# Expert weight streaming: gate/up and down weights merged into one DRAM array, ring slots laid out in load order, chunks of the steady loop loaded in pairs

A Trainium2 kernel in raw Bass, reviewed for correctness before it was run.

## The reference

~~~python
import math
import jax
import jax.numpy as jnp
from jax import lax
import numpy as np
D_MODEL = 1024
BATCH = 1
SEQ = 256
DEPTH = 1
D_MIX = D_MODEL
CONV_WIDTH = D_MIX // 2
CONV_GROUPS = 8
CONV_K = 3
GLA_WIDTH = D_MIX - CONV_WIDTH
GLA_HEADS = 4
GLA_DV = GLA_WIDTH // GLA_HEADS
GLA_DK = GLA_DV // 2
GLA_RANK = 16
GLA_NORMALIZER = 16.0
GLA_CHUNK = 64
N_EXPERTS = 32
TOP_K = 4
D_FF = D_MODEL
SWIGLU_LIMIT = 7.0
SWIGLU_ALPHA = 1.702
MOE_BLOCK = 256
RMS_EPS = 1e-5
D_IN = 3 * CONV_WIDTH + 2 * GLA_HEADS * GLA_DK + 2 * GLA_WIDTH + GLA_RANK
kernel_name = "hybrid_conv_gla_moe_block"
def rmsnorm(x, g):
    xf = x.astype(jnp.float32)
    y = xf * lax.rsqrt(jnp.mean(xf * xf, axis=-1, keepdims=True) + RMS_EPS)
    return (y * g.astype(jnp.float32)).astype(x.dtype)
def gla_chunked(q, k, v, log_a):
    bsz, nh, s, dk = q.shape
    dv = v.shape[-1]
    n = s // GLA_CHUNK
    q = q.reshape(bsz, nh, n, GLA_CHUNK, dk)
    k = k.reshape(bsz, nh, n, GLA_CHUNK, dk)
    v = v.reshape(bsz, nh, n, GLA_CHUNK, dv)
    b = jnp.cumsum(log_a.reshape(bsz, nh, n, GLA_CHUNK, dk), axis=3)
    b_last = b[..., -1:, :]
    q_dec = q * jnp.exp(b)
    k_dec = k * jnp.exp(-b)
    mask = jnp.tril(jnp.ones((GLA_CHUNK, GLA_CHUNK), dtype=bool))
    scores = jnp.where(mask, jnp.einsum('bhncd,bhnjd->bhncj', q_dec, k_dec), 0.0)
    o_intra = jnp.einsum('bhncj,bhnjv->bhncv', scores, v)
    kv = jnp.einsum('bhncd,bhncv->bhndv', k * jnp.exp(b_last - b), v)
    decay = jnp.exp(b_last[..., 0, :])
    def step(state, inp):
        dec, kv_n = inp
        return dec[..., None] * state + kv_n, state
    init = jnp.zeros((bsz, nh, dk, dv), q.dtype)
    _, s_before = lax.scan(step, init, (jnp.moveaxis(decay, 2, 0), jnp.moveaxis(kv, 2, 0)))
    s_before = jnp.moveaxis(s_before, 0, 2)
    o_inter = jnp.einsum('bhncd,bhndv->bhncv', q_dec, s_before)
    return (o_intra + o_inter).reshape(bsz, nh, s, dv)
def hybrid_mixer(h, w_in, conv_w, w_gk_up, b_gk_up, gla_norm_g, w_out):
    bsz, s, _ = h.shape
    sizes = [CONV_WIDTH, CONV_WIDTH, CONV_WIDTH, GLA_HEADS * GLA_DK, GLA_HEADS * GLA_DK,
             GLA_WIDTH, GLA_WIDTH, GLA_RANK]
    splits = [int(v) for v in np.cumsum(sizes)[:-1]]
    proj = h @ w_in
    u_h, gate_b, gate_c, q, k, v, g_out, gk_low = jnp.split(proj, splits, axis=-1)
    u = gate_c * u_h
    u_pad = jnp.pad(u, ((0, 0), (CONV_K - 1, 0), (0, 0)))
    conv = conv_w[0] * u_pad[:, 0:s]
    for i in range(1, CONV_K):
        conv = conv + conv_w[i] * u_pad[:, i:i + s]
    y_conv = gate_b * conv
    gk = gk_low @ w_gk_up + b_gk_up
    log_a = jax.nn.log_sigmoid(gk.astype(jnp.float32)) / GLA_NORMALIZER
    def heads(t, d):
        return t.astype(jnp.float32).reshape(bsz, s, GLA_HEADS, d).transpose(0, 2, 1, 3)
    o = gla_chunked(heads(q, GLA_DK) * (GLA_DK ** -0.5), heads(k, GLA_DK),
                    heads(v, GLA_DV), heads(log_a, GLA_DK))
    o = rmsnorm(o, gla_norm_g)
    o = o.transpose(0, 2, 1, 3).reshape(bsz, s, GLA_WIDTH).astype(h.dtype)
    y_gla = o * jax.nn.silu(g_out)
    return jnp.concatenate([y_conv, y_gla], axis=-1) @ w_out
def moe(h, w_router, b_router, w_gate_up, b_gate_up, w_down, b_down):
    bsz, s, d = h.shape
    t = bsz * s
    xf = h.reshape(t, d)
    logits = (xf @ w_router + b_router).astype(jnp.float32)
    top_v, top_i = lax.top_k(logits, TOP_K)
    gates = jax.nn.softmax(top_v, axis=-1).astype(h.dtype)
    tk = t * TOP_K
    e_flat = top_i.reshape(tk).astype(jnp.int32)
    tok_flat = jnp.repeat(jnp.arange(t, dtype=jnp.int32), TOP_K)
    gate_flat = gates.reshape(tk)
    counts = jnp.zeros((N_EXPERTS,), jnp.int32).at[e_flat].add(1)
    padded = ((counts + MOE_BLOCK - 1) // MOE_BLOCK) * MOE_BLOCK
    pad_end = jnp.cumsum(padded)
    pad_start = pad_end - padded
    grp_start = jnp.cumsum(counts) - counts
    order = jnp.argsort(e_flat, stable=True)
    e_sorted = e_flat[order]
    dest = pad_start[e_sorted] + (jnp.arange(tk, dtype=jnp.int32) - grp_start[e_sorted])
    n_rows = (-(-tk // MOE_BLOCK)) * MOE_BLOCK + N_EXPERTS * MOE_BLOCK
    n_blocks = n_rows // MOE_BLOCK
    row_tok = jnp.full((n_rows,), t, jnp.int32).at[dest].set(tok_flat[order])
    row_gate = jnp.zeros((n_rows,), h.dtype).at[dest].set(gate_flat[order])
    block_expert = jnp.minimum(
        jnp.searchsorted(pad_end, jnp.arange(n_blocks, dtype=jnp.int32) * MOE_BLOCK, side='right'),
        N_EXPERTS - 1).astype(jnp.int32)
    x_pad = jnp.concatenate([xf, jnp.zeros((1, d), xf.dtype)], axis=0)
    x_blocks = x_pad[row_tok].reshape(n_blocks, MOE_BLOCK, d)
    def expert_block(args):
        xb, eid = args
        gu = xb @ w_gate_up[eid] + b_gate_up[eid]
        gate = jnp.minimum(gu[:, :D_FF], SWIGLU_LIMIT)
        up = jnp.clip(gu[:, D_FF:], -SWIGLU_LIMIT, SWIGLU_LIMIT)
        glu = gate * jax.nn.sigmoid(gate * SWIGLU_ALPHA)
        return ((up + 1.0) * glu) @ w_down[eid] + b_down[eid]
    out = lax.map(expert_block, (x_blocks, block_expert)).reshape(n_rows, d)
    y = jnp.zeros((t + 1, d), h.dtype).at[row_tok].add(out * row_gate[:, None])[:t]
    return y.reshape(bsz, s, d)
def setup_inputs(seed: int = 0) -> dict:
    key = jax.random.key(seed)
    ks = jax.random.split(key, 17)
    f32 = jnp.float32
    def nrm(k, shape, scale):
        return jax.random.normal(k, shape, f32) * scale
    return {
        "x": nrm(ks[0], (BATCH, SEQ, D_MODEL), 1.0),
        "norm_mix_g": 1.0 + nrm(ks[1], (DEPTH, D_MODEL), 0.02),
        "w_in": nrm(ks[2], (DEPTH, D_MODEL, D_IN), D_MODEL ** -0.5),
        "conv_w": nrm(ks[3], (DEPTH, CONV_K, CONV_WIDTH), CONV_K ** -0.5),
        "w_gk_up": nrm(ks[4], (DEPTH, GLA_RANK, GLA_HEADS * GLA_DK), GLA_RANK ** -0.5),
        "b_gk_up": nrm(ks[5], (DEPTH, GLA_HEADS * GLA_DK), 0.1),
        "gla_norm_g": 1.0 + nrm(ks[6], (DEPTH, GLA_DV), 0.02),
        "w_out": nrm(ks[7], (DEPTH, D_MIX, D_MODEL), D_MIX ** -0.5),
        "norm_ffn_g": 1.0 + nrm(ks[8], (DEPTH, D_MODEL), 0.02),
        "w_router": nrm(ks[9], (DEPTH, D_MODEL, N_EXPERTS), D_MODEL ** -0.5),
        "b_router": nrm(ks[10], (DEPTH, N_EXPERTS), 0.01),
        "w_gate_up": nrm(ks[11], (DEPTH, N_EXPERTS, D_MODEL, 2 * D_FF), D_MODEL ** -0.5),
        "b_gate_up": nrm(ks[12], (DEPTH, N_EXPERTS, 2 * D_FF), 0.02),
        "w_down": nrm(ks[13], (DEPTH, N_EXPERTS, D_FF, D_MODEL), D_FF ** -0.5),
        "b_down": nrm(ks[14], (DEPTH, N_EXPERTS, D_MODEL), 0.02),
        "norm_final_g": 1.0 + nrm(ks[15], (D_MODEL,), 0.02),
    }
def reference(x, norm_mix_g, w_in, conv_w, w_gk_up, b_gk_up, gla_norm_g, w_out,
              norm_ffn_g, w_router, b_router, w_gate_up, b_gate_up, w_down, b_down,
              norm_final_g):
    for l in range(DEPTH):
        h = rmsnorm(x, norm_mix_g[l])
        x = x + hybrid_mixer(h, w_in[l], conv_w[l], w_gk_up[l], b_gk_up[l],
                             gla_norm_g[l], w_out[l])
        h = rmsnorm(x, norm_ffn_g[l])
        x = x + moe(h, w_router[l], b_router[l], w_gate_up[l], b_gate_up[l],
                    w_down[l], b_down[l])
    return rmsnorm(x, norm_final_g)
_drawn_inputs = setup_inputs
def setup_inputs(seed=0):
    import zlib
    import numpy as np
    out = dict(_drawn_inputs(seed))
    spreads = {}
    factors = {'gla_norm_g': 3.248,
     'b_router': 2.917,
     'b_gate_up': 6.225,
     'b_down': 7.204,
     'norm_final_g': 2.868}
    for name, (base, spread) in spreads.items():
        noise = np.random.default_rng([zlib.crc32(name.encode()), seed]).standard_normal(out[name].shape)
        drawn = base * np.exp(spread * noise) if base else spread * noise
        out[name] = jnp.asarray(drawn.astype(out[name].dtype))
    for name, factor in factors.items():
        out[name] = (out[name] * factor).astype(out[name].dtype)
    return out
~~~

## The kernel before

This version passed the check below.

Parts that the change does not touch are left out, as marked.

~~~python
import numpy as np
import concourse.bass as bass
from concourse import mybir
from contextlib import ExitStack
P = 128
D = 1024
T = 256
TT = T // P
KT = D // P
CONV = 512
CT = CONV // P
TAPS = 3
HEADS = 4
DK = 64
DV = 128
PAIRS = HEADS // 2
CH = 64
NCH = T // CH
RANK = 16
QUAD = 32
NORMALIZER = 16.0
E = 32
TOP = 4
F = 1024
LIMIT = 7.0
ALPHA = 1.702
EPS = 1e-5
SLOTS = 64
BLOCKS = T // SLOTS
EXTRA = T * TOP // SLOTS
TABLE = E + 2 * EXTRA
SPLITS = P // E
assert SPLITS == 4
COL_BGK, COL_GLA, COL_CONV, COL_FFN, COL_MIX = 0, 2, 3, 3 + TAPS * CT, 3 + TAPS * CT + KT
NCOLS = COL_MIX + KT
CHUNK = 4096
SLOT_BYTES = 4 * CHUNK
RING = 12
BIG = 3.0e38
MIX_CHUNKS = 8
MIX_SLOTS = 6
QK, VV, GG, UU, CC, BB, WO = range(7)
ITEM_CHUNKS = 6
HALF = 512
FREE = 11
ORDER = (FREE, 2, 3, 4, 5, 6, 7, 8, 9, 0, 1, 10)
IN_PARTS = {10: 2, 12: 4, 13: 2, 14: 2, 15: 2, 16: 2, 17: 2}
QUARTER = 256
BY_K = CHUNK // KT
HALVES = (0, 4 * BY_K, 8 * BY_K)
PIECES = {(E - 1, 3): HALVES, (E - 2, 4): HALVES, (E - 2, 5): HALVES,
          (E - 1, 4): (0, 2 * BY_K, 4 * BY_K, 8 * BY_K), (E - 1, 5): (0, 2 * BY_K, 6 * BY_K, 8 * BY_K)}
LAST = (E - 1) * ITEM_CHUNKS
SPARE = [ORDER[(LAST + ITEM_CHUNKS + j) % RING] for j in range(RING - ITEM_CHUNKS)]
DMA_SCRATCH = 1024
LOW = DMA_SCRATCH + 544
KEPT = 31168
assert LOW + KEPT + RING * SLOT_BYTES <= 229344
def mix_slot(m):
    return m % MIX_SLOTS
def load_order():
    order = [(it, j) for it in range(E - 2) for j in range(ITEM_CHUNKS)]
    order += [(it, j) for it in (E - 2, E - 1) for j in range(4)]
    return order + [(it, j) for it in (E - 2, E - 1) for j in range(4, ITEM_CHUNKS)]
LOAD_ORDER = load_order()
PLACE_IN_ORDER = {item_chunk: g for g, item_chunk in enumerate(LOAD_ORDER)}
def place_in_order(it, j):
    return PLACE_IN_ORDER[it, j] if isinstance(it, int) else LAST + j
LOOP_FROM, LOOP_TO = 4, E - 2
LOADS_FROM = 4
ROWS_FROM = 0
assert LOOP_FROM % 2 == 0 and LOADS_FROM % 2 == 0 and (LOOP_TO - LOOP_FROM) % 2 == 0 and RING == 2 * ITEM_CHUNKS
assert ROWS_FROM + 2 * TT <= LOOP_FROM
class InLoop:
    def __init__(self, first, odd):
        self.first, self.odd = first, odd
def number(it):
    return it.first + it.odd if isinstance(it, InLoop) else it
def expert_slot(it, j):
    if isinstance(it, InLoop):
        return ORDER[place_in_order(LOOP_FROM + it.odd, j) % RING]
    return ORDER[place_in_order(it, j) % RING]
def loads_by_chunk():
    slots = [1, 2, 1, 1, 1, 1, 0, 0, 0, 0, 0, 0]
    made = []
    for g in range(E * ITEM_CHUNKS):
        slots[ORDER[g % RING]] += 0 if LOAD_ORDER[g] in PIECES else IN_PARTS.get(g, 1)
        made.append(slots[ORDER[g % RING]])
    return made
LOADS = loads_by_chunk()
def expert_loaded(it, j):
    if isinstance(it, int):
        return 16 * LOADS[place_in_order(it, j)]
    if isinstance(it, InLoop):
        return it.first * 8 + (16 * LOADS[place_in_order(LOOP_FROM + it.odd, j)] - 8 * LOOP_FROM)
    return (it + (LOADS[LAST + j] - (E - 1))) * 16
def used_after(it, j):
    if isinstance(it, int):
        return MIX_CHUNKS + place_in_order(it, j) + 1
    return it * ITEM_CHUNKS + (MIX_CHUNKS + j + 1)
def build(nc, x, x_cols, cols_in, w_in, w_gk_down, w_gk_up, w_out, w_router, b_router, w_gate_up, b_gate_up, w_down, w_down_last, b_down, norm_final_g, out):
    f32 = mybir.dt.float32
    f32r = mybir.dt.float32r
    i32 = mybir.dt.int32
    ALU = mybir.AluOpType
    ACT = mybir.ActivationFunctionType
    AX = mybir.AxisListType
    ds = bass.ds
    x_v = x[0].rearrange("(t p) d -> p t d", p=P)
    out_v = out[0].rearrange("(t p) d -> p t d", p=P)
    ctx = ExitStack()
    with ctx:
        def sem(name):
            return ctx.enter_context(nc.semaphore(name))
        def at(name, shape, offset, dt=f32):
            return nc.alloc_sbuf_tensor_at(name, shape, dt, offset=LOW + offset)
        def row(names, offset, limit):
            made = []
            for name, shape, dt in names:
                made.append(at(name, shape, offset, dt))
                offset += -(-4 * int(np.prod(shape[1:])) // 32) * 32
            assert offset <= limit, (names[0][0], offset, limit)
            return made
        def slot_at(i):
            return KEPT + i * SLOT_BYTES
        ring = [at(f"ring{i}", [P, CHUNK], slot_at(i)) for i in range(RING)]
        xs = at("x_sb", [P, TT, D], 0)
        y_t = at("y_t", [P, KT, T], 8192)
        gu_sb, x_t, p_row, p_gate = row((("gu_sb", [P, 2, HALF], f32), ("x_t", [P, KT, SLOTS], f32),
                                         ("p_row", [P, TT, SLOTS], f32), ("p_gate", [P, TT, P], f32)), 8192, 16384)
        x_row = at("x_row", [P, HALF], 8192)
        z = at("z", [P, HALF], 8192 + 2048)
        gates4 = at("gates4", [P, TT, SPLITS, E], 8192 + 2048)
        act, gu_b = row((("act", [P, F // P, SLOTS], f32), ("gu_b", [P, 2, 4, SLOTS], f32)), 16384, 20480)
        (p_t, bdn, gates_t, bias_t, ident, ones, before, slot1, gates, rank1, chosen, table,
         cols, ss, ss3, rest, root, var, lnv, rstd, tmp2, eps_c, one_c, n_items, cnt, more, block_c, boff_c, exp_c, place, extra1,
         hot, n_f, lmax, four, ngt, ssh) = row((
             ("p_t", [P, T], f32), ("bdn", [P, HALF], f32), ("gates_t", [P, TT, P], f32),
             ("bias_t", [P, 2, F // P, E], f32), ("ident", [P, P], f32),
             ("ones", [P, P], f32), ("before", [P, P], f32), ("slot1", [P, P], f32), ("gates", [P, TT, E], f32),
             ("rank1", [P, TT, E], f32), ("chosen", [P, TT, E], f32), ("table", [1, 2 * TABLE], i32),
             ("cols", [P, NCOLS], f32), ("ss", [P, TT], f32),
             ("ss3", [P, 3], f32), ("rest", [P, 2], f32), ("root", [P, TT], f32), ("var", [P, TT], f32), ("lnv", [P, TT], f32), ("rstd", [P, TT], f32), ("tmp2", [P, TT], f32),
             ("eps_c", [P, 1], f32), ("one_c", [P, 1], f32), ("n_items", [1, 2], i32), ("cnt", [E, 1], f32),
             ("more", [E, BLOCKS - 1], f32), ("block_c", [E, BLOCKS - 1], f32), ("boff_c", [E, BLOCKS - 1], f32),
             ("exp_c", [E, 1], f32), ("place", [E, BLOCKS - 1], f32), ("extra1", [E, EXTRA], f32),
             ("hot", [E, BLOCKS - 1, EXTRA], f32), ("n_f", [1, BLOCKS - 1], f32),
             ("lmax", [P, TT, 8], f32), ("four", [P, TT, 8], f32), ("ngt", [P, TT], f32), ("ssh", [P, 2, TT], f32)), 20480, KEPT)
        before_at = 20480 + 4 * 1024 + 2048 + 2 * 512
        table_at = before_at + 2 * 512 + 3 * 256
        g8 = at("g8", [KT, P], before_at)
        table_f = at("table_f", [1, 2 * TABLE], table_at)
        br_bc, lg, left, ex = row((
            ("br_bc", [P, E], f32), ("lg", [P, TT, E], f32), ("left", [P, TT, E], f32),
            ("ex", [P, TT, E], f32)), 18432, 20480)
        gk, la, lb, e_neg, e_rem, k_rem, reset, wgk, gkl = row((
            ("gk", [P, PAIRS, T], f32), ("la", [P, PAIRS, T], f32), ("lb", [P, PAIRS, T], f32),
            ("e_neg", [P, PAIRS, T], f32), ("e_rem", [P, PAIRS, T], f32), ("k_rem", [P, PAIRS, T], f32),
            ("reset", [P, PAIRS * NCH, CH], f32), ("wgk", [P, KT, QUAD], f32), ("gkl", [P, T], f32)),
            slot_at(6), slot_at(7))
        qk, k_dec, q_dec, e_pos, k_row, wgu, bc2 = row((
            ("qk", [P, 2, PAIRS, T], f32), ("k_dec", [P, PAIRS, 2, T], f32), ("q_dec", [P, PAIRS, T], f32),
            ("e_pos", [P, PAIRS, T], f32), ("k_row", [P, TT, PAIRS * P], f32), ("wgu", [P, PAIRS, P], f32), ("bc2", [P, T], f32)),
            slot_at(7), slot_at(8))
        o_r = qk[:, :, :, :].rearrange("p a b t -> p (a b) t")
        o_sq = k_dec[:, :, :, :].rearrange("p a b t -> p (a b) t")
        v_row, state, sc = row((
            ("v_row", [P, TT, HEADS * DV], f32), ("state", [P, NCH - 1, PAIRS, 2, DV], f32),
            ("sc", [P, TT, HEADS, P], f32)), slot_at(8), slot_at(9))
        g_t, sil, conv, u_t = row((
            ("g_t", [P, HEADS, T], f32), ("sil", [P, HEADS, T], f32), ("conv", [P, CT, T], f32),
            ("u_t", [P, CT, T], f32)), slot_at(9), slot_at(10))
        junk = at("junk", [P, D], slot_at(9))
        diag = at("diag", [P, TT, P], slot_at(9) + 2 * 4096)
        h_t, u_pad, wr, wr_g, bc, parts_sb, ident4 = row((
            ("h_t", [P, KT, T], f32), ("u_pad", [P, CT, T + TAPS - 1], f32), ("wr", [P, KT, E], f32),
            ("wr_g", [P, KT, E], f32), ("bc", [P, T], f32), ("parts_sb", [P, P], f32),
            ("ident4", [P, E], f32)), slot_at(10), slot_at(11))
        y_out = at("y_out", [P, TT, D], slot_at(SPARE[0]))
        g_bc = at("g_bc", [P, D], slot_at(SPARE[0]) + 8192)
        slot1x = at("slot1x", [P, BLOCKS, P], slot_at(SPARE[0]) + 12288)
        act_last = at("act_last", [P, F // P, SLOTS], slot_at(SPARE[0]) + 14336)
        x_t_last = at("x_t_last", [P, KT, SLOTS], slot_at(SPARE[1]))
        p_t_last = at("p_t_last", [P, T], slot_at(SPARE[1]) + 2048)
        ACT_END = 768
        DVE_OUT = ((0, 0, HALF), (0, HALF, D), (1, ACT_END, D))
        def act_of(it):
            return act_last if isinstance(it, int) and it == E - 1 else act
        def x_t_of(it):
            return x_t_last if isinstance(it, int) and it == E - 1 else x_t
        def p_t_of(it):
            return p_t_last if isinstance(it, int) and it == E - 1 else p_t
        bank = [ctx.enter_context(nc.psum_tensor(f"bank{i}", [P, 512], f32)) for i in range(4)]
        y2 = [ctx.enter_context(nc.psum_tensor(f"y{t}", [P, 2, HALF], f32)) for t in range(TT)]
# ... lines 195 to 305 left out
        PROJ = [(QK, 0), (QK, 1), ("gk", 0), (VV, 0), (VV, 1), (GG, 0), (GG, 1),
                (UU, 0), (UU, 1), (CC, 0), (CC, 1), (BB, 0), (BB, 1)]
        OUT_BANK = (5, 6, 1, 2, 7)
        TURN_BANK = ((0, 3), (0, 6))
# ... lines 310 to 313 left out
        def weights(it, j):
            return ring[expert_slot(it, j)][:, :].rearrange("p (k a n) -> p k a n", k=4, a=2)
        block = ctx.enter_context(nc.Block())
        @block.sync
        def _(sp):
            def load_qk(i, m0, m1):
                c = slice(m0 * KT * P, m1 * KT * P)
                sp.dma_start(ring[mix_slot(QK)][:, c], w_in[QK][:, c]).then_inc(s_qk[i], 16)
            def load_x_cols(i):
                r = slice(i * KT // 2, (i + 1) * KT // 2)
                sp.dma_start(h_t[:, r, :], x_cols.rearrange("p (k t) -> p k t", k=KT)[:, r, :]).then_inc(s_xc[i], 16)
            load_x_cols(0)
            load_qk(0, 0, 1)
            load_x_cols(1)
            load_qk(1, 1, 2)
            sp.dma_start(wgk[:, :, :], w_gk_down.rearrange("p (k r) -> p k r", k=KT)).then_inc(s_small, 16)
            sp.dma_start(wgu[:, :, :], w_gk_up.rearrange("r (a p) -> r a p", p=P)).then_inc(s_small, 16)
            load_qk(2, 2, 4)
            for t in range(TT):
                sp.dma_start(xs[:, t, :], x_v[:, t, :]).then_inc(s_x[t], 16)
            for c in range(1, MIX_CHUNKS):
                if c == MIX_SLOTS:
                    sp.dma_start(ring[FREE][:, :], w_gate_up[0, 0]).then_inc(s_slot[FREE], 16)
                if c >= MIX_SLOTS:
                    sp.wait_ge(s_used, c - MIX_SLOTS + 1)
                src = w_in[c] if c < WO else w_out[c - WO]
                sp.dma_start(ring[mix_slot(c)][:, :], src).then_inc(s_slot[mix_slot(c)], 16)
            def load(it, j, e, c=slice(0, CHUNK)):
                if isinstance(e, int):
                    src = w_gate_up[e, j][:, c] if j < 4 else w_down[e, j - 4][:, c]
                else:
                    src = (w_gate_up[ds(e, 1), j] if j < 4 else w_down[ds(e, 1), j - 4]).rearrange("e p n -> p (e n)")
                sp.dma_start(ring[expert_slot(it, j)][:, c], src).then_inc(s_slot[expert_slot(it, j)], 16)
            def load_loop():
                with sp.Fori(LOADS_FROM, LOOP_TO, 2) as first:
                    for odd in range(2):
                        for j in range(ITEM_CHUNKS):
                            sp.wait_ge(s_used, first * ITEM_CHUNKS + (odd * ITEM_CHUNKS + j + MIX_CHUNKS - RING + 1))
                            load(InLoop(first, odd), j, first + odd)
            for g, (it, j) in enumerate(LOAD_ORDER):
                if it in range(LOADS_FROM, LOOP_TO):
                    if g == LOADS_FROM * ITEM_CHUNKS:
                        load_loop()
                    continue
                if g > 0:
                    if g < 5:
                        sp.wait_ge(s_used, 2 + g)
                    elif g == 5:
                        sp.wait_ge(s_dec, 3)
                        sp.wait_ge(s_ex, 3)
                        sp.wait_ge(s_kt, 1)
# ... lines 365 to 373 left out
                    elif g == 9:
                        sp.wait_ge(s_used, WO + 1)
                    elif g == 10:
                        sp.wait_ge(s_op, 4)
                    elif g == 11:
                        sp.wait_ge(s_lg, 2)
                    elif g not in IN_PARTS:
                        sp.wait_ge(s_used, MIX_CHUNKS + g - RING + 1)
                    if g in IN_PARTS:
                        parts = IN_PARTS[g]
                        for p in range(parts):
                            if g == 10:
                                if p == 1:
                                    sp.wait_ge(s_used, MIX_CHUNKS)
                            elif p == parts - 1:
                                sp.wait_ge(s_used, MIX_CHUNKS + g - RING + 1)
                            elif g == RING:
                                sp.wait_ge(s_quarter, p + 1)
                            else:
                                sp.wait_ge(s_half, g - RING)
                            load(it, j, it, slice(p * CHUNK // parts, (p + 1) * CHUNK // parts))
                    elif (it, j) in PIECES:
                        ends = PIECES[it, j]
                        for p in range(len(ends) - 1):
                            c = slice(ends[p], ends[p + 1])
                            src = w_gate_up[it, j][:, c] if j < 4 else w_down_last[j - 4][:, c] if it == E - 1 else w_down[it, j - 4][:, c]
                            sp.dma_start(ring[expert_slot(it, j)][:, c], src).then_inc(s_piece[it, j][p], 16)
                    else:
                        load(it, j, it)
            sp.wait_ge(s_items, 1)
            n = sp.value_load(n_items[0:1, 0:1], min_val=E, max_val=E + EXTRA)
            with sp.If(n > E):
                with sp.Fori(E, n) as it:
                    sp.wait_ge(s_table, 1)
                    e = sp.value_load(table[0:1, ds(it, 1)], min_val=0, max_val=E - 1)
                    for j in range(ITEM_CHUNKS):
                        sp.wait_ge(s_used, it * ITEM_CHUNKS + (MIX_CHUNKS + j + 1 - ITEM_CHUNKS))
                        load(it, j, e)
            for i, (t, c0, c1) in enumerate(DVE_OUT):
                sp.wait_ge(s_fin, i + 1)
                sp.dma_start(out_v[:, t, c0:c1], y_out[:, t, c0:c1]).then_inc(s_out, 16)
            sp.wait_ge(s_out, 16 * (len(DVE_OUT) + 1))
        @block.gpsimd
        def _(pool):
# ... lines 418 to 450 left out
            for t in range(TT):
                pool.affine_select(out=sc[:, t, :, :], in_=sc[:, t, :, :], compare_op=ALU.is_ge, fill=0.0,
                                   base=0, pattern=[[0, HEADS], [1, P]], channel_multiplier=-1).then_inc(s_mask, 1)
            pool.wait_ge(s_used, MIX_CHUNKS + LAST + ITEM_CHUNKS - RING + 1)
            pool.iota(slot1x[:, :, :], pattern=[[SLOTS, BLOCKS], [0, 2], [1, SLOTS]], base=1,
                      channel_multiplier=0, allow_small_or_imprecise_dtypes=True).then_inc(s_slot1x, 1)
        @block.scalar
        def _(act_e):
            act_e.preload_act_table_set("natural_log_exp_and_others")
            act_e.dma_start(cols[:, :], cols_in).then_inc(s_cols, 16)
            act_e.wait_ge(s_const, 1)
            def square_sum(t, junk):
# ... lines 463 to 474 left out
            for t in range(TT):
                act_e.wait_ge(s_ss, t + 1)
                rsqrt(t, ss[:, t:t + 1], eps_c[:, 0:1])
            act_e.dma_start(wr[:, :, :], w_router.rearrange("p (k n) -> p k n", k=KT)).then_inc(s_late, 16)
            act_e.dma_start(br_bc[:, :], b_router.partition_broadcast(P)[:, 0, :]).then_inc(s_late, 16)
            act_e.dma_start(bias_t[:, :, :, :], b_gate_up.rearrange("p (a f e) -> p a f e", a=2, f=F // P)).then_inc(s_bias, 16)
            for i in range(SPLITS):
                c = slice(i % 2 * HALF, (i % 2 + 1) * HALF)
                act_e.dma_start(bdn[i * E:(i + 1) * E, :], b_down[0][:, c]).then_inc(s_bias, 16)
            def keep_v(n):
                i = PROJ[n][1]
# ... lines 486 to 548 left out
            def keep_gate_up(it, h):
                act_e.wait_ge(s_used, used_after(it, 2 * h + 1))
                act_e.copy(gu_sb[:, h, :], bank[h][:, :]).then_inc(s_guk, 1)
            def sigmoid(it, h):
# ... lines 553 to 582 left out
            def squares(h, t, done, junk):
                c = slice(h * QUARTER, (h + 1) * QUARTER)
                act_e.activation(junk, y2[t][:, :, c], ACT.Square,
                                 accum_out=ssh[:, h, t:t + 1]).then_inc(done, 1)
            def last_item():
# ... lines 588 to 593 left out
                squares(0, 1, s_sq, x_t[:, :, :])
                act_e.wait_ge(s_dn, E)
                act_e.copy(z[:, QUARTER:HALF], bank[0][:, 0:QUARTER]).then_inc(s_z, 1)
            for it in range(LOOP_FROM):
                evacuate(it, it + 1)
            act_e.wait_ge(s_pref, 1)
            act_e.dma_start(g8[:, :], norm_final_g.rearrange("(k p) -> k p", p=P)).then_inc(s_gfin, 16)
            act_e.wait_ge(s_items, 1)
            n = act_e.value_load(n_items[0:1, 0:1], min_val=E, max_val=E + EXTRA)
            with act_e.Fori(LOOP_FROM, LOOP_TO) as it:
                evacuate(it, it + 1)
            evacuate_last_two()
            with act_e.If(n > E):
                act_e.preload_act_table_set("sigmoid_and_others")
                with act_e.Fori(E, n) as it:
                    keep_gathered(it)
                    evacuate(it, None)
                    act_e.wait_ge(s_y, it * 4 + 4)
                act_e.preload_act_table_set("natural_log_exp_and_others")
# ... lines 613 to 630 left out
        def _(dve):
# ... lines 632 to 637 left out
            def rstd_of(t, total, plus):
                c = slice(t, t + 1)
                dve.tensor_scalar(var[:, c], total, -0.5 / D, plus, ALU.mult, ALU.add).then_inc(s_rstd, 1)
                dve.wait_ge(s_rs, made[0] // 3 + 1)
                dve.wait_ge(s_rstd, made[0] + 1)
                dve.scalar_tensor_tensor(out=tmp2[:, c], in0=root[:, c], scalar=root[:, c], in1=var[:, c],
                                         op0=ALU.mult, op1=ALU.mult).then_inc(s_rstd, 1)
                dve.wait_ge(s_rstd, made[0] + 2)
                dve.scalar_tensor_tensor(out=rstd[:, c], in0=tmp2[:, c], scalar=1.5, in1=root[:, c],
                                         op0=ALU.add, op1=ALU.mult).then_inc(s_rstd, 1)
                dve.wait_ge(s_rstd, made[0] + 3)
                made[0] += 3
            dve.wait_ge(s_cols, 16)
# ... lines 651 to 666 left out
            def keep_scaled(n):
# ... lines 668 to 672 left out
                dst = qk[:, i, :, :] if what == QK else {GG: g_t, UU: u_t}[what][:, 2 * i:2 * i + 2, :]
                dve.tensor_tensor(dst, two_tiles(n), twice(bc2 if what == UU else bc), ALU.mult).then_inc(s_pkd, 1)
            for n in range(3):
                keep_scaled(n)
# ... lines 677 to 704 left out
            def keep_scores(b):
                dve.wait_ge(s_sc, b + 1)
                src = bank[5 + b][:, :].rearrange("p (a t c) -> p t a c", a=PAIRS, t=TT)
                for c in range(2):
                    r = slice(CH * c, CH * (c + 1))
                    dve.tensor_copy(sc[r, :, b:HEADS:2, r], src[r, :, :, r]).then_inc(s_sck, 1)
            for n in range(NCH - 1):
                dve.wait_ge(s_kv, n + 1)
# ... lines 713 to 763 left out
            dve.tensor_tensor(wr_g[:, :, :], wr[:, :, :],
                              cols[:, COL_FFN:COL_FFN + KT].rearrange("p (k a) -> p k a", a=1).broadcast_to([P, KT, E]),
                              ALU.mult).then_inc(s_wr, 1)
            dve.tensor_reduce(ident4[:, :], ident[:, :].rearrange("p (c e) -> p e c", c=SPLITS), AX.X, ALU.add).then_inc(s_id4, 1)
            def add_out(n, t, c0, c1, src):
                dve.wait_ge(s_op, n + 1)
                dve.tensor_tensor(xs[:, t, c0:c1], xs[:, t, c0:c1], src, ALU.add).then_inc(s_x2, 1)
            def choose(t):
                link(dve.scalar_tensor_tensor(out=lg[:, t, :], in0=bank[4][:, t * E:(t + 1) * E], scalar=rstd[:, t:t + 1],
# ... lines 773 to 815 left out
            dve.wait_ge(s_gtk, 1)
            def place_rows(e, slots):
                for t in range(TT):
                    dve.tensor_scalar(p_row[:, t, :], slots, rank1[:, t, ds(e, 1)], rstd[:, t:t + 1],
# ... lines 820 to 908 left out
                    activate_half(b, b, h)
            def times_g(h, t, done):
                def part(x):
                    return x.rearrange("p (a n) -> p a n", a=2)[:, :, h * QUARTER:(h + 1) * QUARTER]
                dve.tensor_tensor(part(y_out[:, t, :]), y2[t][:, :, h * QUARTER:(h + 1) * QUARTER], part(g_bc[:, :]),
                                  ALU.mult).then_inc(done, 1)
            for it in range(LOOP_FROM):
                activate(it)
            n = dve.value_load(n_items[0:1, 0:1], min_val=E, max_val=E + EXTRA)
            with dve.Fori(LOOP_FROM, LOOP_TO) as it:
                activate(it)
            activate_last_two()
            dve.wait_ge(s_gbk, 2)
            dve.wait_ge(s_yl, 4)
            times_g(0, 1, s_xg2)
            dve.wait_ge(s_sq, 1)
            times_g(0, 0, s_xg2)
            with dve.If(n > E):
                dve.wait_ge(s_slot1x, 1)
                with dve.Fori(E, n) as it:
                    e = dve.value_load(table[0:1, ds(it, 1)], min_val=0, max_val=E - 1)
                    b = dve.value_load(table[0:1, ds(it + TABLE, 1)], min_val=0, max_val=(BLOCKS - 1) * P)
                    s1 = slot1x[:, :, :].rearrange("p b s -> p (b s)")
                    dve.wait_ge(s_pt, it)
                    place_rows(e, s1[:, ds(b, SLOTS)])
                    place_gates(e, s1[:, ds(b, P)])
                    keep_turned(it)
                    for h in range(2):
# ... lines 937 to 949 left out
            link(dve.tensor_scalar(var[:, :], ss[:, :], -0.5 / D, -0.5 * EPS, ALU.mult, ALU.add))
            dve.wait_ge(s_rs, made[0] // 3 + 1)
            link(dve.tensor_tensor(tmp2[:, :], root[:, :], root[:, :], ALU.mult))
            link(dve.tensor_tensor(tmp2[:, :], tmp2[:, :], var[:, :], ALU.mult))
# ... lines 954 to 960 left out
        def _(pe):
# ... lines 962 to 965 left out
            def project(n):
# ... lines 967 to 970 left out
                elif n >= 4:
                    pe.wait_ge(s_pkd, n - 3 if n < 7 else n - 5)
                if what == "gk":
                    pe.wait_ge(s_small, 16 * 2)
# ... lines 975 to 996 left out
                if i == 0:
                    pe.wait_ge(s_slot[mix_slot(what)], 16)
                w = chunk_view(what, KT)
                if what == VV:
# ... lines 1001 to 1093 left out
            def out_project(t, n, q, js, last):
                w = ring[mix_slot(WO + n)][:, :].rearrange("p (q k c) -> p q k c", q=2, k=KT)[:, q, :, :]
                if t == 0:
                    pe.wait_ge(s_slot[mix_slot(WO + n)], 16 * (n + 1))
                ks = list(range(CT, KT)) + list(range(CT))
                for j in js:
# ... lines 1100 to 1127 left out
            def sum_parts():
                pe.wait_ge(s_partk, 1)
                pe.wait_ge(s_id4, 1)
                mm(bank[4][:, 0:E], parts_sb[:, :], ident4[:, :], start=True, stop=True).then_inc(s_lg, 1)
            def gather(ts=range(TT)):
                for t in ts:
# ... lines 1134 to 1208 left out
            def fill_table():
                pe.wait_ge(s_hot, 1)
                for a in range(2):
                    for b in range(nb):
                        ins = mm(bank[3][0:1, 128 + a * EXTRA:128 + (a + 1) * EXTRA],
                                 exp_c[:, 0:1] if a == 0 else boff_c[:, b:b + 1], hot[:, b, :],
                                 start=b == 0, stop=b == nb - 1)
                ins.then_inc(s_tab, 1)
# ... lines 1217 to 1220 left out
                    for nn in range(2):
                        i = 2 * t + nn
                        mm(y_ps[t][nn][:, :], gates_t[i * E:(i + 1) * E, t, :], bdn[i * E:(i + 1) * E, :],
                           start=False, stop=False, skip_group_check=True, tile_position=(i * E, 0))
            def gate_up(it, j, ks):
                h = j // 2
                w = weights(it, j)
                in_pieces = isinstance(it, int) and (it, j) in PIECES
                if 0 in ks and not in_pieces:
                    pe.wait_ge(s_slot[expert_slot(it, j)], expert_loaded(it, j))
                for kk in ks:
                    if in_pieces and kk % 2 == 0:
                        pe.wait_ge(s_piece[it, j][kk // 2], 16)
                    k = 4 * (j % 2) + kk
                    if isinstance(it, int) and it == 0 and k == 2:
                        pe.wait_ge(s_xt, 1)
                    for a in range(2):
                        ins = mm(bank[h][a * SLOTS:(a + 1) * SLOTS, :], x_t_of(it)[:, k, :], w[:, kk, a, :],
                                 start=k == 0, stop=k == KT - 1)
                    if isinstance(it, int) and it == 0 and j == 0 and kk < 3:
                        ins.then_inc(s_quarter, 1)
                    elif isinstance(it, int) and it == 0 and kk == 1:
                        ins.then_inc(s_half, 1)
                if 3 in ks:
                    ins.then_inc(s_used, 1)
            def down(it, j, ks):
                w = weights(it, j)
                in_pieces = isinstance(it, int) and (it, j) in PIECES
                if 0 in ks and not in_pieces:
                    pe.wait_ge(s_slot[expert_slot(it, j)], expert_loaded(it, j))
                for kk in ks:
                    if in_pieces and kk % 2 == 0:
                        pe.wait_ge(s_piece[it, j][kk // 2], 16)
                    k = 4 * (j - 4) + kk
                    for a in range(2):
                        ins = mm(bank[0][a * SLOTS:(a + 1) * SLOTS, :], act_of(it)[:, k, :], w[:, kk, a, :],
                                 start=k == 0, stop=k == KT - 1)
                    if isinstance(it, int) and it == 0 and kk == 1:
                        ins.then_inc(s_half, 1)
                if k == KT - 1:
                    ins.then_inc(s_dn, 1)
                    pe.wait_ge(s_dn, number(it) + 1)
                    pe.sem_inc(s_used, 1)
                elif 3 in ks:
                    ins.then_inc(s_used, 1)
            def turn(it, h):
                pe.wait_ge(s_guk, number(it) * 2 + (h + 1))
                if h == 1 or not isinstance(it, int) or it > 0:
                    pe.wait_ge(s_gur, number(it) * 2 + h)
                for f in range(4):
# ... lines 1271 to 1281 left out
            def scatter(it):
# ... lines 1283 to 1287 left out
                for t in range(TT):
                    for nn in range(2):
                        r = slice(nn * SLOTS, (nn + 1) * SLOTS)
                        mm(y_ps[t][nn][:, :], p_t_of(it)[r, t * P:(t + 1) * P], z[r, :],
                           start=first, stop=False, skip_group_check=True).then_inc(s_y, 1)
            def products(it, following):
                known = it if isinstance(it, int) else None
                if known == 0:
# ... lines 1296 to 1337 left out
            def down_half(h, ks):
                w = ring[expert_slot(E - 1, 4 + h)][:, :].rearrange("p (k a n) -> p k a n", k=KT, a=2)
                for k in ks:
                    if k * BY_K in PIECES[E - 1, 4 + h]:
                        pe.wait_ge(s_piece[E - 1, 4 + h][PIECES[E - 1, 4 + h].index(k * BY_K)], 16)
                    for a in range(2):
                        ins = mm(bank[1 - h][a * SLOTS:(a + 1) * SLOTS, 0:QUARTER], act_last[:, k, :], w[:, k, a, :],
# ... lines 1345 to 1353 left out
            def products_last_two():
# ... lines 1355 to 1396 left out
                pe.wait_ge(s_dn, b + 1)
                pe.sem_inc(s_used, 2)
                pe.wait_ge(s_sq, 2)
                pe.wait_ge(s_xg2, 2)
                pe.wait_ge(s_z, b + 1)
                scatter_half(1, s_y)
            for it in range(LOOP_FROM):
                products(it, it + 1)
            pe.wait_ge(s_items, 1)
            n = pe.value_load(n_items[0:1, 0:1], min_val=E, max_val=E + EXTRA)
            with pe.Fori(LOOP_FROM, LOOP_TO, 2) as first:
                for odd in range(2):
                    products(InLoop(first, odd), first + (odd + 1))
            products_last_two()
            with pe.If(n > E):
                with pe.Fori(E, n) as it:
                    pe.wait_ge(s_p, it + 1)
                    pe.wait_ge(s_ptk, it)
                    gather()
                    turn_gathered(it)
                    products(it, None)
_INS = ["x", "x_cols", "cols", "w_in", "w_gk_down", "w_gk_up", "w_out", "w_router", "b_router", "w_gate_up", "b_gate_up",
        "w_down", "w_down_last", "b_down", "norm_final_g"]
def _lay_out(inputs):
    col0 = {UU: 0, BB: CONV, CC: 2 * CONV, QK: 3 * CONV, VV: 4 * CONV, GG: 5 * CONV}
    laid = dict(inputs)
    w = np.asarray(inputs["w_in"])[0].reshape(KT, P, -1).transpose(1, 0, 2)
    laid["w_in"] = np.stack([w[:, :, col0[c]:col0[c] + 512].reshape(P, CHUNK) for c in range(WO)])
    laid["w_in"][QK] = laid["w_in"][QK].reshape(P, KT, 4, P).transpose(0, 2, 1, 3).reshape(P, CHUNK)
    laid["x_cols"] = np.asarray(inputs["x"])[0].T.reshape(KT, P, T).transpose(1, 0, 2).reshape(P, KT * T)
    down = np.zeros((P, KT, QUAD), w.dtype)
    down[:, :, 0:RANK] = w[:, :, 6 * CONV:6 * CONV + RANK]
    laid["w_gk_down"] = down.reshape(P, KT * QUAD)
    up = np.zeros((P // QUAD, QUAD, HEADS * DK), w.dtype)
    up[:, 0:RANK] = np.asarray(inputs["w_gk_up"])[0]
    laid["w_gk_up"] = up.reshape(P, HEADS * DK)
    laid["w_out"] = np.asarray(inputs["w_out"])[0].reshape(KT, P, 2, 2, 256).transpose(2, 1, 3, 0, 4).reshape(2, P, CHUNK)
    gu = np.asarray(inputs["w_gate_up"])[0].reshape(E, 2, 4, P, 2, 2, HALF)
    laid["w_gate_up"] = gu.transpose(0, 5, 1, 3, 2, 4, 6).reshape(E, 4, P, CHUNK)
    dn = np.asarray(inputs["w_down"])[0].reshape(E, 2, 4, P, D)
    last = np.asarray(inputs["w_down"])[0, E - 1].reshape(KT, P, 2, 2, QUARTER)
    laid["w_down_last"] = last.transpose(3, 1, 0, 2, 4).reshape(2, P, CHUNK)
    laid["w_down"] = dn.transpose(0, 1, 3, 2, 4).reshape(E, 2, P, CHUNK)
    laid["w_router"] = np.asarray(inputs["w_router"])[0].reshape(KT, P, E).transpose(1, 0, 2).reshape(P, KT * E)
    laid["b_gate_up"] = np.asarray(inputs["b_gate_up"])[0].reshape(E, 2, F // P, P).transpose(3, 1, 2, 0).reshape(P, 2 * F // P * E)
    by_column = [np.asarray(inputs[name]).reshape(-1, P) for name in ("b_gk_up", "gla_norm_g", "conv_w", "norm_ffn_g", "norm_mix_g")]
    laid["cols"] = np.concatenate(by_column, axis=0).transpose(1, 0)
    return laid
def kernel(**inputs):
    import numpy as _np
    import concourse.bacc as _bacc
    from concourse import mybir as _mybir
    from concourse.bass_utils import run_bass_kernel_spmd as _run
    nc = _bacc.Bacc("TRN2", target_bir_lowering=False, num_devices=1, dynamic_dma_scratch_size=DMA_SCRATCH)
    arrays, args = {}, []
    inputs = _lay_out(inputs)
    for name in _INS:
        a = _np.ascontiguousarray(inputs[name])
        arrays[f"in_{name}"] = a
        args.append(nc.dram_tensor(f"in_{name}", a.shape, _mybir.dt.from_np(a.dtype), kind="ExternalInput").ap())
    args.append(nc.dram_tensor("out", (1, T, D), _mybir.dt.float32, kind="ExternalOutput").ap())
    build(nc, *args)
    r = _run(nc, [arrays], core_ids=[0])
    return r.results[0]["out"]
~~~

## The change

In the steady loop the change halves the number of weight DMAs: two consecutive 16 KiB-per-partition chunks of an expert arrive in one 32 KiB-per-partition transfer. To allow this, gate/up and down weights are repacked into `w_expert` with each chunk pair contiguous per partition. The ring's SBUF addresses follow `ORDER`, so consecutive chunks are neighbours covered by `ring_pair`. A pair signals on the semaphore of its first slot. Items 28 and 29 leave the loop and are loaded chunk by chunk, ahead of the existing special tail.

~~~diff
--- before.py
+++ after.py
@@ -65,12 +65,12 @@
 LOAD_ORDER = load_order()
 PLACE_IN_ORDER = {item_chunk: g for g, item_chunk in enumerate(LOAD_ORDER)}
 def place_in_order(it, j):
     return PLACE_IN_ORDER[it, j] if isinstance(it, int) else LAST + j
-LOOP_FROM, LOOP_TO = 4, E - 2
-LOADS_FROM = 4
+LOOP_FROM, LOOP_TO = 4, E - 4
+PAIRED = range(LOOP_FROM, LOOP_TO)
 ROWS_FROM = 0
-assert LOOP_FROM % 2 == 0 and LOADS_FROM % 2 == 0 and (LOOP_TO - LOOP_FROM) % 2 == 0 and RING == 2 * ITEM_CHUNKS
+assert LOOP_FROM % 2 == 0 and (LOOP_TO - LOOP_FROM) % 2 == 0 and RING == 2 * ITEM_CHUNKS
 assert ROWS_FROM + 2 * TT <= LOOP_FROM
 class InLoop:
     def __init__(self, first, odd):
         self.first, self.odd = first, odd
@@ -79,14 +79,18 @@
 def expert_slot(it, j):
     if isinstance(it, InLoop):
         return ORDER[place_in_order(LOOP_FROM + it.odd, j) % RING]
     return ORDER[place_in_order(it, j) % RING]
+def signal_slot(it, j):
+    in_pair = isinstance(it, InLoop) or isinstance(it, int) and it in PAIRED
+    return expert_slot(it, j - j % 2 if in_pair else j)
 def loads_by_chunk():
     slots = [1, 2, 1, 1, 1, 1, 0, 0, 0, 0, 0, 0]
     made = []
-    for g in range(E * ITEM_CHUNKS):
-        slots[ORDER[g % RING]] += 0 if LOAD_ORDER[g] in PIECES else IN_PARTS.get(g, 1)
-        made.append(slots[ORDER[g % RING]])
+    for g, (it, j) in enumerate(LOAD_ORDER):
+        second = it in PAIRED and j % 2 == 1
+        slots[signal_slot(it, j)] += 0 if second or (it, j) in PIECES else IN_PARTS.get(g, 1)
+        made.append(slots[signal_slot(it, j)])
     return made
 LOADS = loads_by_chunk()
 def expert_loaded(it, j):
     if isinstance(it, int):
@@ -97,9 +101,9 @@
 def used_after(it, j):
     if isinstance(it, int):
         return MIX_CHUNKS + place_in_order(it, j) + 1
     return it * ITEM_CHUNKS + (MIX_CHUNKS + j + 1)
-def build(nc, x, x_cols, cols_in, w_in, w_gk_down, w_gk_up, w_out, w_router, b_router, w_gate_up, b_gate_up, w_down, w_down_last, b_down, norm_final_g, out):
+def build(nc, x, x_cols, cols_in, w_in, w_gk_down, w_gk_up, w_out, w_router, b_router, w_expert, b_gate_up, w_down_last, b_down, norm_final_g, out):
     f32 = mybir.dt.float32
     f32r = mybir.dt.float32r
     i32 = mybir.dt.int32
     ALU = mybir.AluOpType
@@ -121,10 +125,13 @@
                 offset += -(-4 * int(np.prod(shape[1:])) // 32) * 32
             assert offset <= limit, (names[0][0], offset, limit)
             return made
         def slot_at(i):
-            return KEPT + i * SLOT_BYTES
+            return KEPT + ORDER.index(i) * SLOT_BYTES
+        def slot_end(i):
+            return slot_at(i) + SLOT_BYTES
         ring = [at(f"ring{i}", [P, CHUNK], slot_at(i)) for i in range(RING)]
+        ring_pair = [at(f"ring_pair{i}", [P, 2 * CHUNK], KEPT + 2 * i * SLOT_BYTES) for i in range(RING // 2)]
         xs = at("x_sb", [P, TT, D], 0)
         y_t = at("y_t", [P, KT, T], 8192)
         gu_sb, x_t, p_row, p_gate = row((("gu_sb", [P, 2, HALF], f32), ("x_t", [P, KT, SLOTS], f32),
                                          ("p_row", [P, TT, SLOTS], f32), ("p_gate", [P, TT, P], f32)), 8192, 16384)
@@ -156,27 +163,27 @@
         gk, la, lb, e_neg, e_rem, k_rem, reset, wgk, gkl = row((
             ("gk", [P, PAIRS, T], f32), ("la", [P, PAIRS, T], f32), ("lb", [P, PAIRS, T], f32),
             ("e_neg", [P, PAIRS, T], f32), ("e_rem", [P, PAIRS, T], f32), ("k_rem", [P, PAIRS, T], f32),
             ("reset", [P, PAIRS * NCH, CH], f32), ("wgk", [P, KT, QUAD], f32), ("gkl", [P, T], f32)),
-            slot_at(6), slot_at(7))
+            slot_at(6), slot_end(6))
         qk, k_dec, q_dec, e_pos, k_row, wgu, bc2 = row((
             ("qk", [P, 2, PAIRS, T], f32), ("k_dec", [P, PAIRS, 2, T], f32), ("q_dec", [P, PAIRS, T], f32),
             ("e_pos", [P, PAIRS, T], f32), ("k_row", [P, TT, PAIRS * P], f32), ("wgu", [P, PAIRS, P], f32), ("bc2", [P, T], f32)),
-            slot_at(7), slot_at(8))
+            slot_at(7), slot_end(7))
         o_r = qk[:, :, :, :].rearrange("p a b t -> p (a b) t")
         o_sq = k_dec[:, :, :, :].rearrange("p a b t -> p (a b) t")
         v_row, state, sc = row((
             ("v_row", [P, TT, HEADS * DV], f32), ("state", [P, NCH - 1, PAIRS, 2, DV], f32),
-            ("sc", [P, TT, HEADS, P], f32)), slot_at(8), slot_at(9))
+            ("sc", [P, TT, HEADS, P], f32)), slot_at(8), slot_end(8))
         g_t, sil, conv, u_t = row((
             ("g_t", [P, HEADS, T], f32), ("sil", [P, HEADS, T], f32), ("conv", [P, CT, T], f32),
-            ("u_t", [P, CT, T], f32)), slot_at(9), slot_at(10))
+            ("u_t", [P, CT, T], f32)), slot_at(9), slot_end(9))
         junk = at("junk", [P, D], slot_at(9))
         diag = at("diag", [P, TT, P], slot_at(9) + 2 * 4096)
         h_t, u_pad, wr, wr_g, bc, parts_sb, ident4 = row((
             ("h_t", [P, KT, T], f32), ("u_pad", [P, CT, T + TAPS - 1], f32), ("wr", [P, KT, E], f32),
             ("wr_g", [P, KT, E], f32), ("bc", [P, T], f32), ("parts_sb", [P, P], f32),
-            ("ident4", [P, E], f32)), slot_at(10), slot_at(11))
+            ("ident4", [P, E], f32)), slot_at(10), slot_end(10))
         y_out = at("y_out", [P, TT, D], slot_at(SPARE[0]))
         g_bc = at("g_bc", [P, D], slot_at(SPARE[0]) + 8192)
         slot1x = at("slot1x", [P, BLOCKS, P], slot_at(SPARE[0]) + 12288)
         act_last = at("act_last", [P, F // P, SLOTS], slot_at(SPARE[0]) + 14336)
@@ -332,28 +339,31 @@
             for t in range(TT):
                 sp.dma_start(xs[:, t, :], x_v[:, t, :]).then_inc(s_x[t], 16)
             for c in range(1, MIX_CHUNKS):
                 if c == MIX_SLOTS:
-                    sp.dma_start(ring[FREE][:, :], w_gate_up[0, 0]).then_inc(s_slot[FREE], 16)
+                    sp.dma_start(ring[FREE][:, :], w_expert[0, 0][:, 0:CHUNK]).then_inc(s_slot[FREE], 16)
                 if c >= MIX_SLOTS:
                     sp.wait_ge(s_used, c - MIX_SLOTS + 1)
                 src = w_in[c] if c < WO else w_out[c - WO]
                 sp.dma_start(ring[mix_slot(c)][:, :], src).then_inc(s_slot[mix_slot(c)], 16)
             def load(it, j, e, c=slice(0, CHUNK)):
+                at_c = slice(j % 2 * CHUNK + c.start, j % 2 * CHUNK + c.stop)
                 if isinstance(e, int):
-                    src = w_gate_up[e, j][:, c] if j < 4 else w_down[e, j - 4][:, c]
+                    src = w_expert[e, j // 2][:, at_c]
                 else:
-                    src = (w_gate_up[ds(e, 1), j] if j < 4 else w_down[ds(e, 1), j - 4]).rearrange("e p n -> p (e n)")
+                    src = w_expert[ds(e, 1), j // 2, :, at_c].rearrange("e p n -> p (e n)")
                 sp.dma_start(ring[expert_slot(it, j)][:, c], src).then_inc(s_slot[expert_slot(it, j)], 16)
             def load_loop():
-                with sp.Fori(LOADS_FROM, LOOP_TO, 2) as first:
+                with sp.Fori(LOOP_FROM, LOOP_TO, 2) as first:
                     for odd in range(2):
-                        for j in range(ITEM_CHUNKS):
-                            sp.wait_ge(s_used, first * ITEM_CHUNKS + (odd * ITEM_CHUNKS + j + MIX_CHUNKS - RING + 1))
-                            load(InLoop(first, odd), j, first + odd)
+                        for i in range(ITEM_CHUNKS // 2):
+                            sp.wait_ge(s_used, first * ITEM_CHUNKS + (odd * ITEM_CHUNKS + 2 * i + 1 + MIX_CHUNKS - RING + 1))
+                            sp.dma_start(ring_pair[odd * ITEM_CHUNKS // 2 + i][:, :],
+                                         w_expert[ds(first + odd, 1), i].rearrange("e p n -> p (e n)")).then_inc(
+                                             s_slot[signal_slot(InLoop(first, odd), 2 * i)], 16)
             for g, (it, j) in enumerate(LOAD_ORDER):
-                if it in range(LOADS_FROM, LOOP_TO):
-                    if g == LOADS_FROM * ITEM_CHUNKS:
+                if it in PAIRED:
+                    if g == LOOP_FROM * ITEM_CHUNKS:
                         load_loop()
                     continue
                 if g > 0:
                     if g < 5:
@@ -395,9 +405,10 @@
                     elif (it, j) in PIECES:
                         ends = PIECES[it, j]
                         for p in range(len(ends) - 1):
                             c = slice(ends[p], ends[p + 1])
-                            src = w_gate_up[it, j][:, c] if j < 4 else w_down_last[j - 4][:, c] if it == E - 1 else w_down[it, j - 4][:, c]
+                            at_c = slice(j % 2 * CHUNK + ends[p], j % 2 * CHUNK + ends[p + 1])
+                            src = w_down_last[j - 4][:, c] if (it, j // 4) == (E - 1, 1) else w_expert[it, j // 2][:, at_c]
                             sp.dma_start(ring[expert_slot(it, j)][:, c], src).then_inc(s_piece[it, j][p], 16)
                     else:
                         load(it, j, it)
             sp.wait_ge(s_items, 1)
@@ -599,9 +610,9 @@
             act_e.wait_ge(s_pref, 1)
             act_e.dma_start(g8[:, :], norm_final_g.rearrange("(k p) -> k p", p=P)).then_inc(s_gfin, 16)
             act_e.wait_ge(s_items, 1)
             n = act_e.value_load(n_items[0:1, 0:1], min_val=E, max_val=E + EXTRA)
-            with act_e.Fori(LOOP_FROM, LOOP_TO) as it:
+            with act_e.Fori(LOOP_FROM, E - 2) as it:
                 evacuate(it, it + 1)
             evacuate_last_two()
             with act_e.If(n > E):
                 act_e.preload_act_table_set("sigmoid_and_others")
@@ -914,9 +925,9 @@
                                   ALU.mult).then_inc(done, 1)
             for it in range(LOOP_FROM):
                 activate(it)
             n = dve.value_load(n_items[0:1, 0:1], min_val=E, max_val=E + EXTRA)
-            with dve.Fori(LOOP_FROM, LOOP_TO) as it:
+            with dve.Fori(LOOP_FROM, E - 2) as it:
                 activate(it)
             activate_last_two()
             dve.wait_ge(s_gbk, 2)
             dve.wait_ge(s_yl, 4)
@@ -1226,9 +1237,9 @@
                 h = j // 2
                 w = weights(it, j)
                 in_pieces = isinstance(it, int) and (it, j) in PIECES
                 if 0 in ks and not in_pieces:
-                    pe.wait_ge(s_slot[expert_slot(it, j)], expert_loaded(it, j))
+                    pe.wait_ge(s_slot[signal_slot(it, j)], expert_loaded(it, j))
                 for kk in ks:
                     if in_pieces and kk % 2 == 0:
                         pe.wait_ge(s_piece[it, j][kk // 2], 16)
                     k = 4 * (j % 2) + kk
@@ -1246,9 +1257,9 @@
             def down(it, j, ks):
                 w = weights(it, j)
                 in_pieces = isinstance(it, int) and (it, j) in PIECES
                 if 0 in ks and not in_pieces:
-                    pe.wait_ge(s_slot[expert_slot(it, j)], expert_loaded(it, j))
+                    pe.wait_ge(s_slot[signal_slot(it, j)], expert_loaded(it, j))
                 for kk in ks:
                     if in_pieces and kk % 2 == 0:
                         pe.wait_ge(s_piece[it, j][kk // 2], 16)
                     k = 4 * (j - 4) + kk
@@ -1406,18 +1417,20 @@
             n = pe.value_load(n_items[0:1, 0:1], min_val=E, max_val=E + EXTRA)
             with pe.Fori(LOOP_FROM, LOOP_TO, 2) as first:
                 for odd in range(2):
                     products(InLoop(first, odd), first + (odd + 1))
+            for it in range(LOOP_TO, E - 2):
+                products(it, it + 1)
             products_last_two()
             with pe.If(n > E):
                 with pe.Fori(E, n) as it:
                     pe.wait_ge(s_p, it + 1)
                     pe.wait_ge(s_ptk, it)
                     gather()
                     turn_gathered(it)
                     products(it, None)
-_INS = ["x", "x_cols", "cols", "w_in", "w_gk_down", "w_gk_up", "w_out", "w_router", "b_router", "w_gate_up", "b_gate_up",
-        "w_down", "w_down_last", "b_down", "norm_final_g"]
+_INS = ["x", "x_cols", "cols", "w_in", "w_gk_down", "w_gk_up", "w_out", "w_router", "b_router", "w_expert", "b_gate_up",
+        "w_down_last", "b_down", "norm_final_g"]
 def _lay_out(inputs):
     col0 = {UU: 0, BB: CONV, CC: 2 * CONV, QK: 3 * CONV, VV: 4 * CONV, GG: 5 * CONV}
     laid = dict(inputs)
     w = np.asarray(inputs["w_in"])[0].reshape(KT, P, -1).transpose(1, 0, 2)
@@ -1431,13 +1444,14 @@
     up[:, 0:RANK] = np.asarray(inputs["w_gk_up"])[0]
     laid["w_gk_up"] = up.reshape(P, HEADS * DK)
     laid["w_out"] = np.asarray(inputs["w_out"])[0].reshape(KT, P, 2, 2, 256).transpose(2, 1, 3, 0, 4).reshape(2, P, CHUNK)
     gu = np.asarray(inputs["w_gate_up"])[0].reshape(E, 2, 4, P, 2, 2, HALF)
-    laid["w_gate_up"] = gu.transpose(0, 5, 1, 3, 2, 4, 6).reshape(E, 4, P, CHUNK)
+    laid["w_expert"] = np.empty((E, ITEM_CHUNKS // 2, P, 2 * CHUNK), gu.dtype)
+    laid["w_expert"][:, 0:2] = gu.transpose(0, 5, 3, 1, 2, 4, 6).reshape(E, 2, P, 2 * CHUNK)
     dn = np.asarray(inputs["w_down"])[0].reshape(E, 2, 4, P, D)
     last = np.asarray(inputs["w_down"])[0, E - 1].reshape(KT, P, 2, 2, QUARTER)
     laid["w_down_last"] = last.transpose(3, 1, 0, 2, 4).reshape(2, P, CHUNK)
-    laid["w_down"] = dn.transpose(0, 1, 3, 2, 4).reshape(E, 2, P, CHUNK)
+    laid["w_expert"][:, 2] = dn.transpose(0, 3, 1, 2, 4).reshape(E, P, 2 * CHUNK)
     laid["w_router"] = np.asarray(inputs["w_router"])[0].reshape(KT, P, E).transpose(1, 0, 2).reshape(P, KT * E)
     laid["b_gate_up"] = np.asarray(inputs["b_gate_up"])[0].reshape(E, 2, F // P, P).transpose(3, 1, 2, 0).reshape(P, 2 * F // P * E)
     by_column = [np.asarray(inputs[name]).reshape(-1, P) for name in ("b_gk_up", "gla_norm_g", "conv_w", "norm_ffn_g", "norm_mix_g")]
     laid["cols"] = np.concatenate(by_column, axis=0).transpose(1, 0)
~~~

## The check

The check is the build for the chip, then a run in the instruction-level simulator with its race detector on. The run must end, and the outputs must be finite and agree with the reference within bounds. The ways it can end:

A. it passes
B. a data race: two accesses to the same memory (SBUF, PSUM or DRAM) that nothing orders, a PSUM bank conflict among them
C. a semaphore race: a wait that different increments can meet, or an increment or clear that is not ordered with a wait and can change what the wait sees
D. deadlock or hang: instructions wait on each other for ever, whether the build finds the cycle, the simulator stops, or the run times out
E. NaN or inf turns up in an output or on the way
F. wrong values: finite, but they differ from the reference by more than the check allows
G. a read of memory that was never written or still holds another tile's data, or an access out of bounds
H. the build refuses the kernel: no space, an operand or instruction that the hardware rules do not allow, or a check of the builder such as low-precision accumulation
I. the chip stops the program with an error

## The review, before the run

**Addresses.** `slot_at(i)` is now `KEPT + ORDER.index(i) * SLOT_BYTES`. Pair i therefore covers slots `ORDER[2i]` and `ORDER[2i+1]`. Items 4, 6, … start at g%12 = 0 and use pairs 0–2; odd items use pairs 3–5. `odd * ITEM_CHUNKS // 2 + i` gives exactly these. Scratch tensors are still placed by slot id, so their sharing with chunks is unchanged. The old limits `slot_at(i+1)` became `slot_end(i)`, the same 16384 bytes; slot 6's row fills it exactly. The last pair ends where the ring ended.

**Reuse of ring bytes.** A pair load overwrites chunks g-12 and g-11. It waits for `first * ITEM_CHUNKS + (odd * ITEM_CHUNKS + 2 * i + 1 + MIX_CHUNKS - RING + 1)`. For item 4, pair 0 that is 22 = 8 + 13 + 1, so chunk 13 is finished, and chunk 12 before it. Pair 2 waits for the count raised after the last down chunk. PE raises `s_used` in chunk order, so one wait covers both halves.

**Deadlock.** In the pair loop PE needs chunk g, whose load waits at worst for chunk g-11. PE has already finished that chunk, so there is no cycle.

**Slot counts.** Slot 11 is at 1 after g=0, at 5 after g=12 (four parts) and at 6 after item 4's first pair. `expert_loaded(InLoop(4,0), 0)` is 32 + 96 - 32 = 96 = 16·6. Each trip adds 16 to the signalling slot, and `it.first * 8` adds 16 per step of 2. An odd chunk gets its partner's semaphore and value through `signal_slot`. The semaphores of the odd chunks' slots stand still during the loop, and `loads_by_chunk` counts that way. Items 28 and 29 are outside `PAIRED` and return to their own slots. Runtime extra items take the plain branch, and `LOADS[LAST + j]` still describes slots `ORDER[6..11]`.

**Leaving the loop (doubtful).** Item 28 chunk 0 waits only for chunk 156. Its DMA can raise `s_slot[11]` while PE has yet to execute chunk 157's wait on that semaphore. The pair's increment was already seen by PE before chunk 156, and SP learned of it through `s_used`. The new increment is therefore ordered after the one that satisfies chunk 157's wait. Bytes are safe too, because the new DMA writes only slot 11 and chunk 157 lies in slot 2. Slot 2 is reloaded only after count 166.

**Layout.** Gate/up becomes (E, h, P, kh, kk, a, n). Chunk j = 2h + kh sits in row j//2 at offset (j%2)·4096, which `at_c` selects. Down becomes (E, P, jh, kk, D), row 2. Within a chunk the `(k a n)` order is unchanged. For pieces, (31,3) reads `w_expert[31,1]` with the offset, (30,4) and (30,5) read row 2, and (31,4) and (31,5) still read `w_down_last`. Every row of `np.empty` is assigned. `_INS` and the `build` signature agree.

**Dynamic DMA.** Source and destination are both [128, 8192] f32, 32 KiB per row. The expert index is at most 27 in the pair loop. The expert stride is 3·2^20 elements, no longer a power of two, but the array is about 403 MB and offsets fit 32 bits. Merging the size-1 `e` dimension follows the earlier form.

**Loop bounds.** PE runs items 4–27 in the loop, then 28 and 29, then the last two. ACT and DVE go to `E - 2` explicitly, so their trip counts are unchanged. SP's static path loads g = 168–179 one chunk at a time with the ordinary waits.

**Least trust.** The body of `products` is only partly shown, and it now receives 28 and 29 as Python ints. A branch that takes "known" to mean "early" would misfire. The visible tests include those for item 0 or items above 0, and `assert ROWS_FROM + 2 * TT <= LOOP_FROM` suggests a bounded range of items. The exit from the loop, worked out above, comes second.

Numerics: same products, same accumulation order. PSUM banks are not touched by the change.

Chances: A 83%, B 4%, C 4%, D 3%, E 1%, F 2%, G 1%, H 2%, I 0%.

Forecast: A.

## The result

The version read memory that it had not written, or went out of bounds.

~~~text
RuntimeError: Attempt to read data for sbuf tensor ring11_60 (id: 17) accessed memory that's potentially conflicting with
  - ring_pair0_61 (line 120, 
~~~

## The repair

A later version passed the same check. Against the failing version:

~~~diff
--- before.py
+++ after.py
@@ -123,20 +123,20 @@
             for name, shape, dt in names:
                 made.append(at(name, shape, offset, dt))
                 offset += -(-4 * int(np.prod(shape[1:])) // 32) * 32
             assert offset <= limit, (names[0][0], offset, limit)
             return made
         def slot_at(i):
             return KEPT + ORDER.index(i) * SLOT_BYTES
         def slot_end(i):
             return slot_at(i) + SLOT_BYTES
-        ring = [at(f"ring{i}", [P, CHUNK], slot_at(i)) for i in range(RING)]
-        ring_pair = [at(f"ring_pair{i}", [P, 2 * CHUNK], KEPT + 2 * i * SLOT_BYTES) for i in range(RING // 2)]
+        ring_pair = [at(f"ring{i}", [P, 2 * CHUNK], KEPT + 2 * i * SLOT_BYTES) for i in range(RING // 2)]
+        ring = [ring_pair[ORDER.index(i) // 2][:, ORDER.index(i) % 2 * CHUNK:(ORDER.index(i) % 2 + 1) * CHUNK] for i in range(RING)]
         xs = at("x_sb", [P, TT, D], 0)
         y_t = at("y_t", [P, KT, T], 8192)
         gu_sb, x_t, p_row, p_gate = row((("gu_sb", [P, 2, HALF], f32), ("x_t", [P, KT, SLOTS], f32),
                                          ("p_row", [P, TT, SLOTS], f32), ("p_gate", [P, TT, P], f32)), 8192, 16384)
         x_row = at("x_row", [P, HALF], 8192)
         z = at("z", [P, HALF], 8192 + 2048)
         gates4 = at("gates4", [P, TT, SPLITS, E], 8192 + 2048)
         act, gu_b = row((("act", [P, F // P, SLOTS], f32), ("gu_b", [P, 2, 4, SLOTS], f32)), 16384, 20480)
         (p_t, bdn, gates_t, bias_t, ident, ones, before, slot1, gates, rank1, chosen, table,
~~~

## Why

**The fault.** The change gives the same SBUF bytes two separate allocations. `ring = [at(f"ring{i}", [P, CHUNK], slot_at(i)) for i in range(RING)]` makes twelve tensors. `ring_pair = [at(f"ring_pair{i}", [P, 2 * CHUNK], KEPT + 2 * i * SLOT_BYTES) for i in range(RING // 2)]` makes six more on top of them. The steady loop writes through the second set and reads through the first.

**The addresses.** `slot_at(11)` is `KEPT + ORDER.index(11) * SLOT_BYTES`, and `ORDER[0]` is `FREE`, which is 11. So `ring11` starts at `KEPT`. `ring_pair0` also starts at `KEPT` and covers `ring11` and then `ring2`. `ring11` and `ring_pair0` are the names in the visible part of the message. Its `line 120` is, counting back from the repair's hunk at line 123, the `return nc.alloc_sbuf_tensor_at(...)` inside `at`. The message thus points at an allocation and not at a load.

**The order of events.**
- Before the loop, chunks for slot 11 (g = 0 and g = 12) are written through `ring[...]` and read through `weights`, which also takes `ring[...]`. Writer and reader name the same tensor.
- With `first` = 4, `odd` = 0, `i` = 0, the load queue writes `ring_pair[0]`. Those bytes now hold data of `ring_pair0`.
- PE at `InLoop(4, 0)`, chunk 0, takes `ORDER[24 % 12]`, slot 11, and reads `ring[11]`. The bytes are the right weights, but nothing was written to them as `ring11` since the pair load.

Item 4 is the first place where this can occur. The message names neither the instruction nor the trip, so that part is counted from the code.

**Why overlap alone is not the cause.** `SPARE[0]` is `ORDER[192 % 12]`, which is also slot 11. `y_out`, `g_bc`, `slot1x` and `act_last` lie on `ring11` in the version that passed. Sharing bytes is accepted there; what is new is data written under one tensor and read under another.

**The repair.** Both changed lines work together. `ring_pair` becomes the only allocation made for the weight chunks. `ring[i]` becomes a slice of it, `ring_pair[ORDER.index(i) // 2][:, ...]`, with offset `ORDER.index(i) % 2 * CHUNK`. The address works out to the same `KEPT + ORDER.index(i) * SLOT_BYTES`. A pair load and a chunk read now name one tensor, so the checker can follow the written data from one to the other.

No byte, wait or increment moves. In that sense the repair changes the declaration and not the behaviour. It does not switch the check off, and the race detector and the comparison with the reference ran on the repaired kernel and passed. Renaming the allocation from `ring_pair{i}` to `ring{i}` plays no visible part.

The repair leaves the semaphore counts of `signal_slot`, the packing of `w_expert`, the new loop bounds and the unrolled items 28 and 29 as they were. The passing run clears them as causes.

**Not settled.** The message is cut off, so the rest of its list of conflicting tensors is unknown. The exact rule by which the checker decides "potentially conflicting" is inferred from the overlaps that passed. Keeping `ring` as the allocations and issuing two single-chunk loads would also avoid the mixed names, but it gives up the pairing (not run).

## On a chip

Probably no harm: the code puts the pair load and the chunk reads at the same addresses, and PE waits for the pair's full increment of 16, which the Trainium skill's "DMA: Bandwidth & Descriptors" says means that all data has landed. The repair keeps the addresses and the waits, so the objection is the checker's, about which tensor owns the bytes. No run on a chip is shown.

## The review in hindsight

What the review missed belongs under "Addresses", right after this sentence: "Pair i therefore covers slots `ORDER[2i]` and `ORDER[2i+1]`." The arithmetic is right, and the review stopped there. It assumed that equal addresses make a write through `ring_pair` good for a read through `ring`, and never asked which tensor object each side names.

Three lines show the gap. Both lists are made by `at`, so they are separate allocations. `load_loop` writes only `ring_pair[...]`. `weights` reads only `ring[expert_slot(it, j)]`.

"Scratch tensors are still placed by slot id, so their sharing with chunks is unchanged" is true of the old overlaps, but the review did not compare the new one with them. The old ones hand bytes over in time, and the new one mixes names for one piece of data. The file already had the safe form for a second view: `o_r` and `o_sq` are rearranged from `qk` and `k_dec` and not allocated again.

The case for "still holds another tile's data" got 1%. The place named least trusted, the partly shown body of `products`, needed no change in the repair. The work on reuse, semaphore counts, loop exit and layout stands: the repair left all of it unchanged and passed.

## What to carry to other kernels

When a change adds a second tensor over an existing buffer, list for each byte range which tensor object writes it and which one reads it; equal addresses are not enough for this checker. Overlapping allocations passed here while one use replaced another in time, and failed when one allocation wrote data that another read. If two shapes must see the same data, allocate once at the larger shape and slice the smaller views from it.
